# A change to a kernel

A Trainium2 kernel in raw Bass. Each change is traced through the code before it is run; then its result is given, and at the end why.

## The inputs

From the reference program:

~~~python
D_MODEL = 1024
BATCH = 1
SEQ = 1024
DEPTH = 1
GRID_W = 64
CTX_LEN = 256
HEAD_DIM = 64
ATTN_WIDTH = D_MODEL // 2
N_Q_HEADS = ATTN_WIDTH // HEAD_DIM
N_KV_HEADS = N_Q_HEADS // 4
Q_PER_KV = N_Q_HEADS // N_KV_HEADS
KV_WIDTH = N_KV_HEADS * HEAD_DIM
WINDOW = 128
BLOCK = 128
ROPE_BASE = 10000.0
RWKV_WIDTH = D_MODEL // 2
RWKV_HEAD_DIM = 64
RWKV_HEADS = RWKV_WIDTH // RWKV_HEAD_DIM
DECAY_LORA = 32
ICLR_LORA = 32
GATE_LORA = 96
RWKV_IN_WIDTH = 3 * RWKV_WIDTH + DECAY_LORA + ICLR_LORA + GATE_LORA
SHORT_CONV = 3
N_BRANCHES = 2
IN_WIDTH = ATTN_WIDTH + 2 * KV_WIDTH + RWKV_IN_WIDTH + N_BRANCHES * D_MODEL
D_FF = 4 * D_MODEL
N_MOD = 6
NORM_EPS = 1e-6
LNX_EPS = 1e-5 * RWKV_HEAD_DIM
IN_SPLITS = [ATTN_WIDTH, ATTN_WIDTH + KV_WIDTH, ATTN_WIDTH + 2 * KV_WIDTH,
             ATTN_WIDTH + 2 * KV_WIDTH + RWKV_IN_WIDTH]
DEPTH_2 = 2
SGU_HEADS = 4
SGU_HEAD_DIM = 64
SGU_W = SGU_HEADS * SGU_HEAD_DIM
CHUNK = 128
FNET_GROUPS = 4
FNET_GROUP_DIM = 64
V_DIM = 128
def setup_inputs(seed=0):
    out = dict(first_inputs(seed))
    for name, value in second_inputs(seed + 1).items():
        if name != "x":
            out[name + "_2"] = value
    return out
def setup_inputs(seed=0):
    import zlib
    import numpy as np
    out = dict(_drawn_inputs(seed))
    spreads = {}
    factors = {'ctx': 4.329,
     'norm1_g': 3.337,
     'sink': 64.0,
     'decay_w0': 3.139,
     'decay_w2': 3.361,
     'k_k': 8.0,
     'k_a': 2.74,
     'lnx_w': 8.0,
     'lnx_b': 8.0,
     'ctx_2': 7.539,
     'c_ctx_2': 3.0,
     'b_ada_2': 4.355,
     'sgu_norm_2': 8.0,
     'b_sgu_2': 8.0,
     'q_lora_norm_2': 8.0,
     'kv_lora_norm_2': 8.0,
     'q_norm_2': 8.0,
     'k_norm_2': 8.0}
    for name, (base, spread) in spreads.items():
        noise = np.random.default_rng([zlib.crc32(name.encode()), seed]).standard_normal(out[name].shape)
        drawn = base * np.exp(spread * noise) if base else spread * noise
        out[name] = jnp.asarray(drawn.astype(out[name].dtype))
    for name, factor in factors.items():
        out[name] = (out[name] * factor).astype(out[name].dtype)
    return out
~~~

## The kernel

This version passes the check below. Parts that the changes do not touch are left out, as marked.

~~~python
from contextlib import ExitStack
import numpy as np
import concourse.bass as bass
from concourse import mybir
F32 = mybir.dt.float32
I32 = mybir.dt.int32
U32 = mybir.dt.uint32
F32R = mybir.dt.float32r
ALU = mybir.AluOpType
ACT = mybir.ActivationFunctionType
AX = mybir.AxisListType
P = 128
D = 1024
KT = D // P
L = 1024
C = 256
T = L + C
# ... lines 18 to 26 left out
    def __init__(self, nc, name):
        self.nc, self.name, self.sems, self.stack = nc, name, [], ExitStack()
# ... lines 29 to 31 left out
    def sb(self, name, shape, dt=F32, side="left"):
        return self.stack.enter_context(self.nc.sbuf_tensor(f"{self.name}_{name}", shape, dt, side=side))
    def ps(self, name, shape, dt=F32):
        return self.stack.enter_context(self.nc.psum_tensor(f"{self.name}_{name}", shape, dt))
    def sem(self, name):
        self.sems.append(self.nc.alloc_semaphore(name=f"{self.name}_{name}"))
        return self.sems[-1]
    def slots(self, name, n=2):
        return [self.sem(f"{name}{b}") for b in range(n)]
# ... lines 41 to 46 left out
    def __init__(self, eng, sem, i=None, per=0):
        self.eng, self.sem, self.i, self.per, self.n = eng, sem, i, per, 0
# ... lines 49 to 58 left out
        self.nc, self.stack = nc, ExitStack()
# ... lines 60 to 64 left out
    def load(self, eng, *sources):
        self.parts, c = len(sources), 0
        for x in sources:
            eng.dma_start(self.raw[:, :, c:c + x.shape[2]], x).then_inc(self.full, 16)
            c += x.shape[2]
# ... lines 70 to 77 left out
class SplitWeights:
    def __init__(self, nc, s, kt, ps_full, uses, ahead=None):
# ... lines 80 to 90 left out
    def load(self, sp, b, ordinal, source):
        sp.wait_ge(self.split_done[b], ordinal)
        sp.dma_start(self.raw[b], source).then_inc(self.full[b], 16)
# ... lines 94 to 109 left out
    def multiply(self, pe, b, ordinal, rhs, kt, spans, ps, rows=P, ready=None):
# ... lines 111 to 130 left out
class Modulation:
    W = 512
    BLOCK = 4 * W
    ALL = 6 * D // BLOCK
    def __init__(self, nc, s, ident, conds, w_ada, b_ada, mod, banks, ring=None, part=(0, ALL)):
        self.first, self.BLOCKS = part[0], part[1] - part[0]
        self.LOADS = self.BLOCKS * KT
        self.nc, self.ident, self.conds, self.w_ada, self.b_ada = nc, ident, conds, w_ada, b_ada
        self.mod, self.banks = mod, banks
        self.cond_rows, self.silu_sb = s.sb("cond", [2 * KT, P]), s.sb("silu_sb", [P, KT, 32])
        if ring is None:
            room = s.sb("w_ada", [P, 6, self.BLOCK])
            ring = [room[:, e] for e in range(6)]
        self.w, self.ring = ring, len(ring)
# ... lines 145 to 149 left out
    def load_small(self, eng):
# ... lines 151 to 160 left out
    def load(self, eng):
        for e in range(self.LOADS):
            b, k = self.first + e // KT, e % KT
            if e >= self.ring:
                eng.wait_ge(self.w_used[e % self.ring], e // self.ring)
            eng.dma_start(self.w[e % self.ring], self.w_ada[k * P:(k + 1) * P, b * self.BLOCK:(b + 1) * self.BLOCK]
                          ).then_inc(self.w_full[e % self.ring], 16)
    def pad(self, dve):
        self.nc.vector.memset(self.silu_sb[:], 0.0).then_inc(self.padded, 1)
        self.nc.vector.memset(self.rows[:], 0.0).then_inc(self.padded, 1)
    def turn_conds(self, pe):
        pe.wait_ge(self.cond_loaded, 32)
        self.nc.tensor.transpose(self.banks[0][:, 0:2 * KT], self.cond_rows[:], self.ident[0:2 * KT, 0:2 * KT]
                                 ).then_inc(self.cond_turned, 1)
    def silu(self, act):
        act.wait_ge(self.cond_turned, 1)
        act.wait_ge(self.padded, 1)
        self.nc.scalar.activation(self.silu_sb[:, :, 0:2], self.banks[0][:, 0:2 * KT].rearrange("p (j k) -> p k j", j=2),
                                  ACT.Silu).then_inc(self.silu_done, 1)
    def multiply(self, pe, e):
# ... lines 181 to 183 left out
        pe.wait_ge(self.w_full[e % self.ring], 16 * (e // self.ring + 1))
# ... lines 185 to 188 left out
        mm.then_inc(self.w_used[e % self.ring], 1)
    def read_out(self, dve, b):
        e = b * KT + KT - 1
        dve.wait_ge(self.bias_loaded, 128)
        dve.wait_ge(self.w_used[e % self.ring], e // self.ring + 1)
        self.nc.vector.tensor_tensor(self.rows[:, b], self.banks[b], self.rows[:, b], ALU.add).then_inc(self.read, 1)
    def turn(self, pe, b):
        pe.wait_ge(self.read, b + 1)
        for c in range(4):
            tr = self.nc.tensor.transpose(self.banks[b][:, c * P:(c + 1) * P], self.rows[:, b, c * P:(c + 1) * P],
                                          self.ident)
        tr.then_inc(self.turned, 1)
    def put_out(self, dve, b):
        dve.wait_ge(self.turned, b + 1)
        return self.nc.vector.tensor_copy(
            self.mod[:, 16 * (self.first + b):16 * (self.first + b) + 16].rearrange("p (q c) j -> p q c j", c=4),
            self.banks[b].rearrange("p (c q m) -> p q c m", q=4, m=32)[:, :, :, 0:2])
def first_norm(nc, name, ident, x, ctx, g_vec, conds, w_ada, b_ada, mod, h, room, y):
    TT = T // P
    tiles = [(k, t0, n) for t0, n in CHUNKS for k in range(KT)]
    NU = len(tiles)
    RING = 6
    with Stage(nc, name) as s:
        rows = room[:, 0:TT * D].rearrange("p (t d) -> p t d", t=TT)
        ring = [room[:, (TT + 2 * e) * D:(TT + 2 * e + 2) * D] for e in range(2)] + [
            y[:, 2 * e * D:(2 * e + 2) * D] for e in range(2)]
        more = s.sb("ring", [P, RING - len(ring), 2 * D])
        ring += [more[:, e] for e in range(RING - len(ring))]
# ... lines 217 to 224 stand in the diff
        gained, turned, whole_done, hi_done = s.sem("gained"), s.sem("turned"), s.sem("whole"), s.sem("hi")
        lo_done = s.slots("lo")
        biased, g_turned, g_read = s.sem("biased"), s.sem("g_turned"), s.sem("g_read")
# ... lines 228 to 234 left out
        with nc.Block() as block:
            @block.sync
            def _(sp):
                sp.dma_start(g_rows[:], g_vec.rearrange("(k p) -> k p", p=P)).then_inc(g_loaded, 16)
# ... lines 239 to 243 left out
            def _(pool):
                m.load_small(pool)
                for u in own[1]:
                    lo(pool, 1, u)
            @block.scalar
            def _(act):
# ... lines 250 to 257 left out
                for u, (k, t0, n) in enumerate(tiles):
                    act.wait_ge(whole_done, u + 1)
                    nc.scalar.activation(h[0][:, k, t0:t0 + n], whole[:, u % 4, 0:n], ACT.Copy).then_inc(hi_done, 1)
            @block.tensor
            def _(pe):
                def turn(u):
# ... lines 264 to 266 left out
                    for i in range(n // P):
                        t = t0 // P + i
                        mm = nc.tensor.matmul(ph[:, u % 5, i * P:(i + 1) * P], rows[:, t, k * P:(k + 1) * P],
                                              diag[:, t], start=True, stop=True)
# ... lines 271 to 297 stand in the diff
                nc.vector.reciprocal(rs[:], rs[:]).then_inc(inv_done, 1)
                dve.wait_ge(inv_done, 1)
                for t in range(TT):
# ... lines 301 to 303 left out
                m.put_out(dve, 0).then_inc(biased, 1)
                dve.wait_ge(g_read, 1)
# ... lines 306 to 310 left out
                for u, (k, t0, n) in enumerate(tiles):
# ... lines 312 to 316 left out
                    nc.vector.tensor_scalar(whole[:, u % 4, 0:n], ph[:, u % 5, 0:n], gain[:, j, k:k + 1],
                                            mod[:, k:k + 1, j], ALU.mult, ALU.add).then_inc(whole_done, 1)
                    if u and u - 1 in own[0]:
# ... lines 320 to 328 stand in the diff
        self.nc, self.ones, self.ident, self.groups, self.g_vec, self.ss, self.bc = (nc, ones, ident, groups, g_vec,
                                                                                     ss, bc)
        self.spans = [(n, c0, min(512, gr[2] - c0)) for n, gr in enumerate(groups) for c0 in range(0, gr[2], 512)]
        self.first_tile = [sum(w for _, _, w in self.spans[:m]) // P for m in range(len(self.spans))]
        self.TT = sum(w for _, _, w in self.spans) // P
# ... lines 334 to 349 left out
    def load(self, sp):
        if self.g_vec is not None:
            with self.nc.allow_non_contiguous_dma("a vector into columns"):
                sp.dma_start(self.g[:], self.g_vec.rearrange("(k p) -> p k", p=P)).then_inc(self.g_loaded, 16)
# ... lines 354 to 476 left out
        self.nc, self.ident, self.acc, self.gates, self.norm, self.banks = nc, ident, acc, gates, norm, banks
# ... lines 478 to 481 left out
    def load(self, sp):
        for t in range(T // P):
            if t >= 8:
                sp.wait_ge(self.turned, KT)
            sp.dma_start(self.rows[t % 8], self.acc[t * P:(t + 1) * P, :]).then_inc(self.loaded[t], 16)
# ... lines 487 to 517 left out
        ss, bc, pc = s.ps("ss", [P, 512]), s.ps("bc", [P, 2, 512]), s.ps("pc", [P, C // P, KT, P])
        norm = Norm(nc, s, ones, ident, [(xT, 0, L, xT, None, None)], g_vec, ss, bc)
        side = beside(s, [s.ps("side", [P, 512])[:]])
# ... lines 521 to 523 left out
            def _(sp):
                norm.load(sp)
                for t in range(C // P):
                    sp.dma_start(rows[:, t], ctx[t * P:(t + 1) * P, :]).then_inc(row_loaded[t], 16)
            @block.gpsimd
            def _(pool):
                side.load_small(pool)
                side.load(pool)
# ... lines 532 to 567 left out
    TT = L // P
# ... lines 569 to 571 left out
        pg, ps = s.ps("pg", [P, D]), s.ps("ps", [P, 3, D])
# ... lines 573 to 602 left out
            def _(act):
                act.wait_ge(spread, 1)
                nc.scalar.activation(gate_row[:], pg[:], ACT.Copy).then_inc(gate_ready, 1)
            @block.gpsimd
            def _(pool):
                pool.wait_ge(gate_ready, 1)
                for t in range(1, TT, 2):
                    weigh(pool, 1, t)
# ... lines 611 to 626 left out
            def _(sp):
                sp.dma_start(dst[:], dram).then_inc(loaded, 16)
                sp.wait_ge(loaded, 16)
# ... lines 630 to 635 left out
        part = s.sb("part", [P, 2, 512])
        ps = s.ps("ps", [P, 3, 512])
# ... lines 638 to 661 left out
            def _(pool):
                for m in range(2, NT):
                    w.split(pool, m % 2, m // 2, full=32 * (m // 2 + 1) if m < 4 else 80)
# ... lines 665 to 721 left out
        ps = s.ps("ps", [P, 2, 2, 512])
# ... lines 723 to 726 left out
            def _(sp):
                with sp.Fori(0, NT // 2) as i:
                    for b in range(2):
                        w.load(sp, b, i, by_tiles(w_gl)[:, :, bass.ds(i * (2 * P) + b * P, P)])
                ahead.load(sp, *sources)
            @block.gpsimd
            def _(pool):
                with pool.Fori(1, NT // 2) as i:
                    for b in range(2):
                        w.split(pool, b, i)
                ahead.split(pool)
            @block.tensor
            def _(pe):
                with pe.Fori(0, NT // 2) as i:
                    for b in range(2):
                        pe.wait_ge(ps_free[b], i)
                        w.multiply(pe, b, i, h, KT, LAT, ps[:, b])
            @block.vector
            def _(dve):
                for b in range(2):
                    w.first_low(dve, b)
# ... lines 748 to 766 left out
        ps = s.ps("ps", [P, 2, 3, 512])
        cw_loaded, zeroed, tail_conv = s.sem("cw"), s.sem("zeroed"), s.sem("tail")
# ... lines 769 to 790 left out
            def _(pool):
                with pool.Fori(1, 7) as i:
                    for b in range(2):
                        w.split(pool, b, i)
# ... lines 795 to 849 left out
def window_attention(nc, name, cst, ident, qT, kT, v, sink, yT, ahead, source):
# ... lines 851 to 865 left out
    with Stage(nc, name) as s:
# ... lines 867 to 878 left out
        side_done = s.sem("side")
        o_done, turned_out, y_copied, chain_sem = s.sem("o"), s.sem("turned_out"), s.sem("y_copied"), s.sem("chain")
        with nc.Block() as block:
            @block.sync
            def _(sp):
                sp.dma_start(window[:], cst["window"][:, 1]).then_inc(loaded, 16)
                sp.dma_start(sk[:], sink.partition_broadcast(P)).then_inc(loaded, 16)
                ahead.load(sp, source)
            @block.gpsimd
            def _(pool):
                ahead.split(pool)
# ... lines 890 to 982 left out
            def _(dve):
# ... lines 984 to 1032 left out
                for u in range(len(STEPS)):
# ... lines 1034 to 1036 left out
                    if u and u % 4 == 0:
                        copy_out(u // 4 - 1)
                    if u + 2 < len(STEPS):
# ... lines 1040 to 1046 stand in the diff
    with Stage(nc, name) as s:
        kvec, g2 = s.sb("kvec", [P, 4]), s.sb("g2", [96, 512])
# ... lines 1049 to 1055 stand in the diff
                                                        s.sem("spread"), s.sem("keys"))
        g_ready, g_done, g_copied = s.sem("g_ready"), s.sem("g_done"), s.sem("g_copied")
        g_stored = s.slots("g_stored")
        with nc.Block() as block:
            @block.sync
            def _(sp):
# ... lines 1062 to 1077 stand in the diff
                        act.wait_ge(summed, q - 2)
                    nc.scalar.activation(sq[:, q % 3, 0:n], kk[:, m, t0:t0 + n], ACT.Square).then_inc(squared, 1)
                act.wait_ge(clamped, 1)
                nc.scalar.activation(rs[:], rs[:], ACT.Sqrt).then_inc(rooted, 1)
                for m in range(4):
# ... lines 1083 to 1099 stand in the diff
                    for c in range(n // P):
# ... lines 1101 to 1110 stand in the diff
                        pe.wait_ge(keys_done, q - 2)
                    for c in range(n // P):
                        for j in range(2):
                            mm = nc.tensor.matmul(bc[64 * j:64 * j + 64, q % 3, c * P:(c + 1) * P],
# ... lines 1115 to 1134 stand in the diff
                nc.vector.reciprocal(rs[:], rs[:]).then_inc(inv_done, 1)
                for q, (m, t0, n) in enumerate(units):
# ... lines 1137 to 1142 stand in the diff
        self.names, self.since = [x for x in names if x not in late], since
    def at(self, i, *name, ahead=0):
        return self.before(i + ahead) + (self.names if i + ahead < self.since else self.late).index(name) + 1
# ... lines 1146 to 1148 left out
RCH = 64
HALF_E = 0.5 * float(np.exp(-0.5))
def recurrence(nc, name, eye, masks, reset, lora_w, ka, rkv, kk, lora_in, S, y, w):
# ... lines 1152 to 1166 left out
    with Stage(nc, name) as s:
        banks = [s.ps(f"ps{d}", [P, 4, 512]) for d in dirs]
# ... lines 1169 to 1171 left out
        dve_chain, passed = s.slots("dve_chain"), s.sem("passed")
# ... lines 1173 to 1188 left out
        with nc.Block() as block:
            @block.tensor
            def _(pe):
                def lora(i, ahead, q):
# ... lines 1193 to 1204 left out
                def turn(i, final):
# ... lines 1206 to 1352 left out
            def _(dve):
# ... lines 1354 to 1382 left out
                def turn(i, final):
# ... lines 1384 to 1414 left out
                    for c in cs:
                        for d in dirs:
# ... lines 1417 to 1428 left out
                            nc.vector.tensor_tensor(S[:, d], S[:, d], end, ALU.mult).then_inc(dve_done[d], 1)
# ... lines 1430 to 1433 left out
            def _(pool):
                def gates(i, ahead, d):
# ... lines 1436 to 1444 left out
                    nc.gpsimd.tensor_tensor(kn, kn, rkv[:, 4:8, t], ALU.mult).then_inc(pool_ahead[d], 1)
# ... lines 1446 to 1449 left out
                def turn(i, final):
# ... lines 1451 to 1455 left out
                    for d in dirs:
                        nc.gpsimd.tensor_copy(w[d]["v"], rkv[:, 8:12, bass.ds(tokens(i, d), P)]).then_inc(pool_done[d], 1)
                    for lv in range(LEVELS):
                        for d in dirs:
# ... lines 1460 to 1466 left out
                            nc.gpsimd.tensor_tensor(b["lv"][:, lv % 2], b["ab"][:, :, 0],
                                                    masks[:, d, lv].unsqueeze(1).to_broadcast([P, 8, RCH]), ALU.mult
                                                    ).then_inc(pool_done[d], 1)
# ... lines 1470 to 1483 stand in the diff
                lwa=[2, 4, P], e=[2, 4, P], en=[4, P], end=[4, 2], kr=[4, 2, 2, RCH], bn=[2, 4, P], v=[4, P],
# ... lines 1485 to 1529 stand in the diff
    LNX_EPS = 1e-5 * 64
    NU = len(units)
    with Stage(nc, name) as s:
        vec_rows, vec = s.sb("vec_rows", [16, P]), s.sb("vec", [P, 6, 4])
        lora_w = s.sb("lora_w", [65, 2, 512])
# ... lines 1535 to 1538 left out
        pm, pb, pa = s.ps("pm", [P, 512]), s.ps("pb", [P, 512]), s.ps("pa", [P, 2, 512])
        ss = s.ps("ss", [P, 4 * NU, 2])
        vec_loaded, loaded, zeroed, g_loaded, vec_done = (s.sem("vec_loaded"), s.sem("loaded"), s.sem("zeroed"),
                                                          s.slots("g_loaded", 4), s.sem("vec"))
# ... lines 1543 to 1552 left out
        side = beside(s, [px[:, b] for b in range(3)])
        bc = [pm[:], pb[:], pa[:, 0], pa[:, 1]]
# ... lines 1555 to 1558 left out
        with nc.Block() as block:
            @block.gpsimd
            def _(pool):
                nc.gpsimd.memset(lora_w[:], 0.0).then_inc(zeroed, 1)
# ... lines 1563 to 1576 left out
            def _(sp):
                for j, v in enumerate((k_a, r_k.rearrange("h k -> (h k)"), lnx_w, lnx_b)):
                    sp.dma_start(vec_rows[4 * j:4 * j + 4], v.rearrange("(k p) -> k p", p=P)).then_inc(vec_loaded, 16)
                sp.dma_start(ones64[:], cst["ones64"]).then_inc(loaded, 16)
                sp.wait_ge(zeroed, 1)
                for d in range(2):
                    sp.dma_start(lora_w[32:64, d], iclr_a2[d]).then_inc(loaded, 16)
                    sp.dma_start(lora_w[64:65, d], iclr_a0[d:d + 1]).then_inc(loaded, 16)
                def part(dram, q):
# ... lines 1586 to 1588 left out
                for q in range(4):
                    sp.dma_start(g[:, q], part(g_dram, q)).then_inc(g_loaded[q], 16)
                ya.load(sp)
                for q in range(4, NU):
                    sp.wait_ge(done, q - 3)
                    sp.dma_start(g[:, q % 4], part(g_dram, q)).then_inc(g_loaded[q % 4], 16)
# ... lines 1595 to 1715 left out
        ps = s.ps("ps", [P, 2, len(spans), 512])
# ... lines 1717 to 1721 left out
            def _(sp):
                w.load(sp, 1, 0, source(1))
                with sp.Fori(1, tiles // 2) as i:
                    for b in range(2):
                        w.load(sp, b, i, source(i * 2 + b))
            @block.gpsimd
            def _(pool):
                with pool.Fori(1, tiles // 2) as i:
                    for b in range(2):
                        w.split(pool, b, i)
# ... lines 1732 to 1765 left out
        for x, gate, t0, n in parts:
# ... lines 1767 to 1771 left out
class BranchAhead:
    def __init__(self, nc, name, dram, mats):
        self.stack, self.dram, self.mats = ExitStack(), dram, mats
        self.room = self.stack.enter_context(nc.sbuf_tensor(name, [P, 4, L], F32, side=RIGHT))
        self.w = self.stack.enter_context(nc.sbuf_tensor(name + "_w", [P, 2, 4, P], F32, side=RIGHT))
        self.loaded = nc.alloc_semaphore(name=name + "_loaded")
    def load(self, sp):
        sp.dma_start(self.room[:], by_tiles(self.dram)).then_inc(self.loaded, 16)
        for j in range(2):
            sp.dma_start(self.w[:, j], by_tiles(self.mats[j])[:, :, 0:P]).then_inc(self.loaded, 16)
# ... lines 1782 to 1788 left out
        part = s.sb("part", [P, 2, L])
        rows = s.sb("rows", [P, 4, D])
        ps = s.ps("ps", [P, 2, 4, 512])
# ... lines 1792 to 1893 left out
        ps = s.ps("ps", [P, 2, 2, 512])
        ss, bc = s.ps("ss", [P, 512]), s.ps("bc", [P, 2, 512])
# ... lines 1896 to 1921 left out
            def _(pool):
                tiles(pool, lambda b, q, i: w.split(pool, b, up_no(q, i)),
                      lambda b, q, i: w.split(pool, b, down_no(q, i)))
# ... lines 1925 to 2003 left out
        ss = s.sb("ss", [P, rows])
        groups = [(*gr[:3], h, *gr[4:]) for gr in groups]
        bank = s.ps("bank", [P, 8, 512])
        ps, pv = bank[:, 0:6].rearrange("p (a c) t -> p a c t", a=2), bank[:, 6:8]
# ... lines 2008 to 2039 left out
            def _(pool):
                for m in range(len(TILES) + 2):
                    w.split(pool, m % 2, m // 2, full=16 * (m // 2 + 1) + (16 if m in (7, 9) else 0))
# ... lines 2043 to 2141 left out
        self.nc, self.ones, self.ident, self.parts, self.rs, self.sq, self.ss = nc, ones, ident, parts, rs, sq, ss
        self.units = [(i, t0, n) for i, (_, _, _, _, spans) in enumerate(parts) for t0, n in spans]
        self.first = [sum(n for _, _, n in self.units[:u]) // P for u in range(len(self.units))]
        TT = sum(n for _, _, n in self.units) // P
# ... lines 2146 to 2170 left out
        for i, (_, _, width, _, _) in enumerate(self.parts):
# ... lines 2172 to 2180 left out
    def enter(self, s, bc):
        self.bc, self.g = bc, s.sb("norm_g", [P, len(self.parts), 2])
        self.loaded, self.spread, self.done = s.sem("norm_loaded"), s.sem("norm_spread"), s.sem("norm_done")
    def load(self, sp):
        with self.nc.allow_non_contiguous_dma("a vector into columns"):
            for i, (_, tiles, _, vec, _) in enumerate(self.parts):
                sp.dma_start(self.g[:, i, 0:tiles], vec.rearrange("(k p) -> p k", p=P)).then_inc(self.loaded, 16)
    def spreads(self, pe):
        for u, (_, _, n) in enumerate(self.units):
# ... lines 2190 to 2208 left out
        self.nc, self.ident, self.uT, self.vn, self.mixT, self.pT, self.pz = nc, ident, uT, vn, mixT, pT, pz
# ... lines 2210 to 2224 left out
    def turn(self, pe):
        pe.wait_ge(self.loaded, 96)
        for h in range(4):
            tr = self.nc.tensor.transpose(self.pT[:, h * P:(h + 1) * P], self.wr[:, h], self.ident)
        tr.then_inc(self.turned, 1)
# ... lines 2230 to 2255 left out
        self.nc, self.cst, self.fT, self.mixT, self.sines = nc, cst, fT, mixT, sines
        self.pz, self.pm, self.py, self.pmid = pz, pm, py, pmid
# ... lines 2258 to 2281 left out
        for q, (t0, n, h, _) in enumerate(self.HT):
# ... lines 2283 to 2287 left out
        for q, (t0, n, h, _) in enumerate(self.HT):
# ... lines 2289 to 2304 left out
        for q, (_, _, h, _) in enumerate(self.HT):
# ... lines 2306 to 2313 left out
        for q, (_, _, h, _) in enumerate(self.HT):
# ... lines 2315 to 2340 left out
        for q, (_, _, h, _) in enumerate(self.HT):
# ... lines 2342 to 2345 left out
        py, sines = self.py, self.sines
        for q, (t0, n, h, _) in enumerate(self.HT):
# ... lines 2348 to 2358 left out
        gate = TokenGate(nc, s, ident, *gate_of, bank[:, 3], bank[:, 4:6])
# ... lines 2360 to 2362 left out
            def _(sp):
                norms.load(sp)
                gate.load(sp)
                four.load(sp)
                load_ahead(sp)
# ... lines 2368 to 2377 left out
            def _(act):
                gate.copy(act)
                four.keep(act)
                four.keep_sines(act)
            @block.vector
            def _(dve):
                norms.scale(dve)
                four.fold_even(dve)
                gate.apply(dve)
                four.write(dve)
            @block.gpsimd
            def _(pool):
                four.fold_odd(pool)
# ... lines 2391 to 2400 left out
    columns = [0] + [sum(x[2] for x in units[:e]) // P for e in part_end]
# ... lines 2402 to 2413 left out
        raw, side = s.sb("raw", [P, 2, W]), s.sb("side", [P, 2, W])
# ... lines 2415 to 2421 left out
        ss = [bank[:, 6 + j, 0:2 * (columns[j + 1] - columns[j])].rearrange("p (c h) -> p c h", h=2) for j in range(2)]
# ... lines 2423 to 2426 left out
                                                       s.sem("side"), s.sem("rope_out"))
# ... lines 2428 to 2633 left out
def attend(nc, name, ident, q_nope, q_rope, k_nope, k_rope, v, q0, blocks, k0, mixT, ahead=None, source=None):
# ... lines 2635 to 2642 left out
    with Stage(nc, name) as s:
# ... lines 2644 to 2653 left out
        with nc.Block() as block:
            @block.sync
            def _(sp):
                if ahead is not None:
                    ahead.load(sp, source)
            @block.gpsimd
            def _(pool):
                if ahead is not None:
                    ahead.split(pool)
# ... lines 2663 to 2719 left out
            def _(act):
                for u in range(len(PAIRS)):
# ... lines 2722 to 2725 left out
                    for j in heads:
                        if nt > SPLIT:
# ... lines 2728 to 2730 left out
                            nc.scalar.activation(probT[:, j, SPLIT:nt], pS[:, j, SPLIT * P:NK].rearrange(
                                "p (k t) -> p k t", t=P), ACT.Copy).then_inc(copied_a[j], 1)
# ... lines 2733 to 2776 left out
def col(mod, n, j=0):
    return mod[:, n * KT:(n + 1) * KT, j]
def first_mixers(nc, cst, ident, ones, a, scratch, mod, next_mod, branches):
    w_in = a["w_in"][0]
    c_rw = WQ + 2 * WKV
    def sb(stack, name, shape, dt=F32):
        return stack.enter_context(nc.sbuf_tensor(name, shape, dt))
    y = branches.enter_context(nc.sbuf_tensor("y", [P, 4, L], F32, side=RIGHT))
    with ExitStack() as recur:
        lora_in = sb(recur, "lora_in", [65, T])
        rkv = sb(recur, "rkv", [P, 12, T])
        with ExitStack() as with_h:
            lora_a, lora_b = flat(y[:])[:, 0:T], flat(y[:])[0:32, T:2 * T]
# ... lines 2790 to 2797 left out
            project_qkv(nc, "qkv", cst, ident, h, w_in, qT, kT, v, flat(y[:]), ahead)
            ahead = WeightsAhead(nc, "rkv_first", KT)
            window_attention(nc, "window", cst, ident, qT, kT, v, a["sink"][0], y, ahead, cols[:, :, c_rw:c_rw + P])
            project_rwkv(nc, "rkv", h, w_in[:, c_rw:c_rw + WRW], a["conv_w"][0], rkv, lora_a, lora_b, ahead, y[:],
# ... lines 2802 to 2811 stand in the diff
                           lambda *args: Modulation(nc, args[0], ident, (a["c_2"][0], a["c_ctx_2"]), a["w_ada_2"][0],
                                                    a["b_ada_2"][0], next_mod, *args[1:]))
    return y, ya
def first_rest(nc, ident, ones, a, scratch, mod, xT, y, ya, branches):
    def sb(stack, name, shape, dt=F32):
        return stack.enter_context(nc.sbuf_tensor(name, shape, dt))
# ... lines 2818 to 2833 left out
def choose_tokens(nc, name, ones, ident, norm_groups, w_router, groups, idx, gain, quarter_idx, h_dram, acc_dram,
                  load_ahead, beside=None):
# ... lines 2836 to 2843 left out
    with Stage(nc, name) as s:
# ... lines 2845 to 2854 left out
        ps = s.ps("ps", [P, 2, KT, P])
        norm = Norm(nc, s, ones, ident, norm_groups, None, ps[:, 0, 0:4].rearrange("p k t -> p (k t)"),
                    pT[:].rearrange("p (b t) -> p b t", b=3))
        row_turned, row_copied, row_stored = s.sem("row_turned"), s.sem("row_copied"), s.slots("row_stored")
        zero_set, zero_stored = s.sem("zero_set"), s.sem("zero_stored")
        side = None if beside is None else beside(s, [pT[:, b * 512:(b + 1) * 512] for b in range(3)])
# ... lines 2861 to 2886 left out
            def _(pool):
                nc.gpsimd.memset(zero[:], 0.0).then_inc(zero_set, 1)
                if side is not None:
                    side.load_small(pool)
                    side.load(pool)
# ... lines 2892 to 3027 left out
class ExpertWeights:
    PIECES = KT // 2
    def __init__(self, nc, name, w_gate, w_up):
        self.stack, self.mats = ExitStack(), (w_gate, w_up)
        self.room = self.stack.enter_context(nc.sbuf_tensor(name + "_room", [P, self.PIECES, 2, 1024], F32, side=RIGHT))
        self.full = [nc.alloc_semaphore(name=f"{name}_full{c}") for c in range(self.PIECES)]
# ... lines 3034 to 3036 left out
    def load(self, sp, e, c):
        for j, w in enumerate(self.mats):
            sp.dma_start(self.room[:, c, :, j * FE:(j + 1) * FE],
                         w[e].rearrange("(k p) f -> p k f", p=P)[:, 2 * c:2 * c + 2]).then_inc(self.full[c], 16)
# ... lines 3041 to 3325 left out
    def sb(stack, name, shape, dt=F32, side="left"):
        return stack.enter_context(nc.sbuf_tensor(nm + name, shape, dt, side=side))
# ... lines 3328 to 3383 left out
    scratch = {name: nc.dram_tensor("s_" + name, shape, F32, kind="Internal").ap()
               for name, shape in (("gates", (2 * D, L)), ("g", (512, L)), ("ya", (512, L)),
                                   ("h", (T, D)), ("acc", (T, D)))}
    with ExitStack() as stack:
        def sb(name, shape):
            return stack.enter_context(nc.sbuf_tensor(name, shape, F32))
        ident, ones = sb("ident", [P, P]), sb("ones", [P, P])
        mod, mods = sb("mod", [P, 6 * KT, 2]), [sb("mod2_0", [P, 6 * KT, 2])]
# ... lines 3392 to 3435 left out
    masks = np.zeros((2, 8, 64, 64), f)
    for lv in range(6):
        b = 1 << lv
        masks[0, lv] = (i // b % 2 == 1) & (j // b == i // b - 1)
    masks[0, 6], masks[0, 7] = j < i, j <= i
    masks[1] = masks[0].transpose(0, 2, 1)
# ... lines 3442 to 3462 left out
    arrays, a, cst = {}, {}, {}
# ... lines 3464 to 3474 left out
~~~

## The check

Each version is built for the chip and then run in the instruction-level simulator with its race detector on. The run must end, and the outputs must be finite and agree with the reference within bounds. A version can fail by a data race, a semaphore race, a deadlock, NaN or inf, wrong values, a read of memory that it has not written, or a refusal by the build. The simulator fills memory that was never written with NaN and refuses most reads of bytes that still belong to an earlier tile.

## Change 1, to the kernel above

~~~diff
--- before.py
+++ after.py
@@ -217,8 +217,8 @@
         g_rows, g, gain = s.sb("g_rows", [KT, P]), s.sb("g", [P, KT]), s.sb("gain", [P, 2, KT])
         sq, rs, diag = s.sb("sq", [P, D]), s.sb("rs", [P, TT]), s.sb("diag", [P, TT, P])
         whole = s.sb("whole", [P, 4, 512])
-        pm, ph = s.ps("pm", [P, 3, 512]), s.ps("ph", [P, 5, 512])
-        m = Modulation(nc, s, ident, conds, w_ada, b_ada, mod, [pm[:, b] for b in range(3)], ring)
+        pm, ph = s.ps("pm", [P, 2, 512]), s.ps("ph", [P, 5, 512])
+        m = Modulation(nc, s, ident, conds, w_ada, b_ada, mod, [pm[:, 0]], ring, part=(0, 1))
         g_loaded, row_loaded = s.sem("g"), s.slots("row", TT)
         squared, mean_done, rooted, inv_done, diag_done = (s.sem("squared"), s.sem("mean"), s.sem("rooted"),
                                                            s.sem("inv"), s.sem("diag"))
@@ -271,27 +271,19 @@
                     mm.then_inc(turned, 1)
                 m.turn_conds(pe)
                 pe.wait_ge(g_loaded, 16)
-                nc.tensor.transpose(pm[:, 2, 0:KT], g_rows[:], ident[0:KT, 0:KT]).then_inc(g_turned, 1)
+                nc.tensor.transpose(pm[:, 1, 0:KT], g_rows[:], ident[0:KT, 0:KT]).then_inc(g_turned, 1)
                 for e in range(KT):
                     m.multiply(pe, e)
                 m.turn(pe, 0)
                 pe.wait_ge(diag_done, 1)
                 pe.wait_ge(g_read, 1)
-                e = KT
                 for u in range(NU):
                     turn(u)
-                    if u >= 5 and u % 2:
-                        m.multiply(pe, e)
-                        e += 1
-                for e in range(e, m.LOADS):
-                    m.multiply(pe, e)
-                for b in range(1, m.BLOCKS):
-                    m.turn(pe, b)
             @block.vector
             def _(dve):
                 m.pad(dve)
                 dve.wait_ge(g_turned, 1)
-                nc.vector.tensor_copy(g[:], pm[:, 2, 0:KT]).then_inc(g_read, 1)
+                nc.vector.tensor_copy(g[:], pm[:, 1, 0:KT]).then_inc(g_read, 1)
                 dve.wait_ge(squared, TT)
                 nc.vector.tensor_scalar(rs[:], rs[:], 1.0 / D, EPS, ALU.mult, ALU.add).then_inc(mean_done, 1)
                 dve.wait_ge(rooted, 1)
@@ -320,9 +312,6 @@
                         lo(dve, 0, u - 1)
                 if NU - 1 in own[0]:
                     lo(dve, 0, NU - 1)
-                for b in range(1, m.BLOCKS):
-                    m.read_out(dve, b)
-                    m.put_out(dve, b)
 class Norm:
     PAIRS = KT // 2
     def __init__(self, nc, s, ones, ident, groups, g_vec, ss, bc, work=None):
@@ -1040,7 +1029,52 @@
                         maxima(u + 2)
                 outputs(len(STEPS) - 1)
                 copy_out(NB - 1)
-def prepare_recurrence(nc, name, cst, ident, rkv, lora_a, lora_b, k_k, gate_g2, kk, lora_in, g_dram):
+class RecurrenceConstants:
+    def __init__(self, nc, name, stack):
+        def sb(x, shape, dt=F32):
+            return stack.enter_context(nc.sbuf_tensor(f"{name}_{x}", shape, dt))
+        self.nc = nc
+        self.masks = sb("masks", [P, 2, 8, RCH], mybir.dt.bfloat16)
+        self.eye = sb("eye", [P, RCH])
+        self.reset = sb("reset", [P, 512], mybir.dt.bfloat16)
+        self.lora_w = sb("lora_w", [65, 2, 2, 512])
+        self.ka = sb("ka", [P, 2, 4])
+        self.S = sb("S", [P, 2, 4, RCH])
+    def enter(self, s):
+        self.masks32 = s.sb("masks32", [P, 2, 8, RCH])
+        self.ka_loaded, self.lora_loaded, self.mask_loaded = s.sem("ka"), s.sem("lora"), s.sem("mask")
+        self.zeroed, self.started, self.eye_loaded = s.sem("zeroed"), s.sem("started"), s.sem("eye")
+    def start(self, pool):
+        self.nc.gpsimd.memset(self.lora_w[:], 0.0).then_inc(self.started, 1)
+    def load(self, sp, cst, decay_w0, decay_w2, iclr_a0, iclr_a2, k_a):
+        with self.nc.allow_non_contiguous_dma("a vector into columns"):
+            sp.dma_start(self.ka[:, 0], k_a.rearrange("(k p) -> p k", p=P)).then_inc(self.ka_loaded, 16)
+        sp.dma_start(self.masks32[:], cst["masks"]).then_inc(self.mask_loaded, 16)
+        for h in range(2):
+            sp.dma_start(self.eye[64 * h:64 * h + 64], cst["ident"][0:64, 0:64]).then_inc(self.eye_loaded, 16)
+        sp.wait_ge(self.started, 1)
+        for d in range(2):
+            sp.dma_start(self.lora_w[0:32, d, 0], decay_w2[d]).then_inc(self.lora_loaded, 16)
+            sp.dma_start(self.lora_w[32:64, d, 1], iclr_a2[d]).then_inc(self.lora_loaded, 16)
+            sp.dma_start(self.lora_w[64:65, d, 0], decay_w0[d:d + 1]).then_inc(self.lora_loaded, 16)
+            sp.dma_start(self.lora_w[64:65, d, 1], iclr_a0[d:d + 1]).then_inc(self.lora_loaded, 16)
+    def landed(self, sp):
+        sp.wait_ge(self.lora_loaded, 128)
+        sp.wait_ge(self.eye_loaded, 32)
+    def reset_states(self, dve):
+        nc = self.nc
+        nc.vector.memset(self.reset[:], 1.0).then_inc(self.zeroed, 1)
+        nc.vector.memset(self.S[:], 0.0)
+        dve.wait_ge(self.zeroed, 1)
+        nc.vector.memset(self.reset[:].rearrange("p (a t) -> p a t", t=RCH)[:, :, 0:1], 0.0)
+    def derive(self, dve):
+        nc = self.nc
+        dve.wait_ge(self.ka_loaded, 16)
+        nc.vector.tensor_scalar(self.ka[:, 1], self.ka[:, 0], -1.0, 1.0, ALU.mult, ALU.add)
+        dve.wait_ge(self.mask_loaded, 16)
+        nc.vector.tensor_copy(self.masks[:], self.masks32[:])
+def prepare_recurrence(nc, name, cst, ident, rkv, lora_a, lora_b, k_k, gate_g2, kk, lora_in, g_dram, consts, vectors,
+                       beside, y):
     units = [(m, t0, n) for m in range(4) for t0, n in CHUNKS]
     TT = T // P
     first = [m * TT + t0 // P for m, t0, _ in units]
@@ -1049,7 +1083,11 @@
         pick = s.sb("pick", [P, 2])
         sq, rs = s.sb("sq", [P, 3, 512]), s.sb("rs", [P, 4 * TT, 2])
         hg, gout = s.sb("hg", [96, L]), s.sb("gout", [P, 2, L])
-        ss, bc, pg = s.ps("ss", [P, 4 * TT, 2]), s.ps("bc", [P, 3, 512]), s.ps("pg", [P, 2, 2, 512])
+        ss, bc, pg = s.ps("ss", [P, 4 * TT, 2]), s.ps("bc", [P, 3, 512]), s.ps("pg", [P, 2, 512])
+        pm = s.ps("pm", [P, 2, 512])
+        consts.enter(s)
+        side = beside(s, [pm[:, b] for b in range(2)])
+        lora_read = s.sem("lora_read")
         loaded, scaled, squared, summed, picked = (s.sem("loaded"), s.sem("scaled"), s.sem("squared"),
                                                    s.sem("summed"), s.sem("picked"))
         clamped, rooted, inv_done, spread, keys_done = (s.sem("clamped"), s.sem("rooted"), s.sem("inv"),
@@ -1062,16 +1100,27 @@
                 with nc.allow_non_contiguous_dma("a vector into columns"):
                     sp.dma_start(kvec[:], k_k.rearrange("(k p) -> p k", p=P)).then_inc(loaded, 16)
                 sp.dma_start(g2[:], gate_g2).then_inc(loaded, 16)
+                consts.load(sp, cst, *vectors)
                 for m in range(4):
                     sp.wait_ge(g_copied, m + 1)
                     sp.dma_start(g_dram[m * P:(m + 1) * P, :], gout[:, m % 2]).then_inc(g_stored[m % 2], 16)
                 for b in range(2):
                     sp.wait_ge(g_stored[b], 32)
+                consts.landed(sp)
+            @block.gpsimd
+            def _(pool):
+                consts.start(pool)
+                side.load_small(pool)
+                side.load(pool)
+                pool.wait_ge(g_ready, 1)
+                pool.wait_ge(lora_read, 2)
+                nc.gpsimd.memset(y, 0.0)
             @block.scalar
             def _(act):
                 nc.scalar.activation(hg[0:64, :], lora_a[64:128, 0:L], ACT.Sigmoid)
                 nc.scalar.activation(hg[64:96, :], lora_b[0:32, 0:L], ACT.Sigmoid).then_inc(g_ready, 1)
-                nc.scalar.activation(lora_in[0:32, :], lora_a[0:32, :], ACT.Tanh)
+                nc.scalar.activation(lora_in[0:32, :], lora_a[0:32, :], ACT.Tanh).then_inc(lora_read, 1)
+                side.silu(act)
                 for q, (m, t0, n) in enumerate(units):
                     act.wait_ge(scaled, q + 1)
                     if q >= 3:
@@ -1083,17 +1132,18 @@
                     act.wait_ge(g_done, m + 1)
                     if m >= 2:
                         act.wait_ge(g_stored[m % 2], 16)
-                    nc.scalar.activation(gout[:, m % 2], pg[:, m % 2].rearrange("p c t -> p (c t)"), ACT.Copy
+                    nc.scalar.activation(gout[:, m % 2], pg[:].rearrange("p c t -> p (c t)"), ACT.Copy
                                          ).then_inc(g_copied, 1)
             @block.tensor
             def _(pe):
                 def gate(m):
-                    if m >= 2:
-                        pe.wait_ge(g_copied, m - 1)
+                    if m:
+                        pe.wait_ge(g_copied, m)
                     for c in range(2):
-                        mm = nc.tensor.matmul(pg[:, m % 2, c], g2[:, m * P:(m + 1) * P], hg[:, c * 512:(c + 1) * 512],
+                        mm = nc.tensor.matmul(pg[:, c], g2[:, m * P:(m + 1) * P], hg[:, c * 512:(c + 1) * 512],
                                               start=True, stop=True)
                     mm.then_inc(g_done, 1)
+                side.turn_conds(pe)
                 pe.wait_ge(picked, 1)
                 for q, (m, t0, n) in enumerate(units):
                     pe.wait_ge(squared, q + 1)
@@ -1101,10 +1151,12 @@
                         mm = nc.tensor.matmul(ss[:, first[q] + c], sq[:, q % 3, c * P:(c + 1) * P], pick[:],
                                               start=True, stop=True)
                     mm.then_inc(summed, 1)
+                    if q % 3 == 2:
+                        side.multiply(pe, q // 3)
                 pe.wait_ge(loaded, 32)
                 pe.wait_ge(g_ready, 1)
                 gate(0)
-                gate(1)
+                e = 4
                 pe.wait_ge(inv_done, 1)
                 for q, (m, t0, n) in enumerate(units):
                     if q >= 3:
@@ -1115,20 +1167,30 @@
                                                   rs[:, first[q] + c, j:j + 1].to_broadcast([P, 64]), ident,
                                                   start=True, stop=True, tile_position=(0, 64 * j))
                     mm.then_inc(spread, 1)
-                    if q in (3, 6):
+                    if q in (2, 5, 8):
                         gate(q // 3 + 1)
+                    if q % 2:
+                        side.multiply(pe, e)
+                        e += 1
+                for e in range(e, side.LOADS):
+                    side.multiply(pe, e)
+                    if e == KT + 1:
+                        side.turn(pe, 0)
+                side.turn(pe, 1)
             @block.vector
             def _(dve):
                 for j in range(2):
                     nc.vector.memset(pick[64 * j:64 * j + 64, 1 - j:2 - j], 0.0)
                     last = nc.vector.memset(pick[64 * j:64 * j + 64, j:j + 1], 1.0)
                 last.then_inc(picked, 1)
+                side.pad(dve)
                 dve.wait_ge(loaded, 32)
                 for m, t0, n in units:
                     nc.vector.tensor_scalar(kk[:, m, t0:t0 + n], rkv[:, 4 + m, t0:t0 + n], kvec[:, m:m + 1], None,
                                             ALU.mult).then_inc(scaled, 1)
-                nc.vector.tensor_copy(lora_in[32:64, :], lora_a[32:64, :])
+                nc.vector.tensor_copy(lora_in[32:64, :], lora_a[32:64, :]).then_inc(lora_read, 1)
                 nc.vector.memset(lora_in[64:65, :], 1.0)
+                consts.reset_states(dve)
                 dve.wait_ge(summed, len(units))
                 nc.vector.tensor_scalar(rs[:], ss[:], 1e-24, None, ALU.max).then_inc(clamped, 1)
                 dve.wait_ge(rooted, 1)
@@ -1137,6 +1199,10 @@
                     dve.wait_ge(spread, q + 1)
                     nc.vector.tensor_tensor(kk[:, m, t0:t0 + n], kk[:, m, t0:t0 + n], bc[:, q % 3, 0:n], ALU.mult
                                             ).then_inc(keys_done, 1)
+                consts.derive(dve)
+                for b in range(2):
+                    side.read_out(dve, b)
+                    side.put_out(dve, b)
 class Order:
     def __init__(self, names, late=(), since=0):
         self.late = names
@@ -1470,14 +1536,8 @@
                         if lv >= LEVELS - 2 and not final:
                             gates(i, 1, lv - (LEVELS - 2))
                 all_turns(pool, prepare, turn)
-def run_recurrences(nc, name, cst, ident, rkv, kk, lora_in, decay_w0, decay_w2, iclr_a0, iclr_a2, k_a, y):
+def run_recurrences(nc, name, consts, rkv, kk, lora_in, y):
     with Stage(nc, name) as s:
-        masks = s.sb("masks", [P, 2, 8, RCH], mybir.dt.bfloat16)
-        eye = s.sb("eye", [P, RCH])
-        reset = s.sb("reset", [P, 512], mybir.dt.bfloat16)
-        lora_w = s.sb("lora_w", [65, 2, 2, 512])
-        ka = s.sb("ka", [P, 2, 4])
-        S = s.sb("S", [P, 2, 4, RCH])
         w = []
         for d in range(2):
             t = {n: s.sb(f"{n}{d}", [P, *shape]) for n, shape in dict(
@@ -1485,45 +1545,8 @@
                 ab=[8, 2, RCH], an=[8, 2, RCH], tok=[3, 8, RCH], lv=[2, 8, RCH], x=[2, 8, RCH],
                 t=[8, RCH]).items()}
             w.append({n: x[:] for n, x in t.items()})
-        with Stage(nc, name + "_init") as s2:
-            masks32 = [w[d]["ab"].rearrange("p s q i -> p (s q i)")[:, 0:512].rearrange("p (l i) -> p l i", i=64)
-                       for d in range(2)]
-            ka_loaded, lora_loaded, mask_loaded = s2.sem("ka"), s2.sem("lora"), s2.slots("mask")
-            zeroed, started = s2.sem("zeroed"), s2.sem("started")
-            eye_loaded = s2.sem("eye")
-            with nc.Block() as block:
-                @block.gpsimd
-                def _(pool):
-                    nc.gpsimd.memset(lora_w[:], 0.0).then_inc(started, 1)
-                @block.sync
-                def _(sp):
-                    with nc.allow_non_contiguous_dma("a vector into columns"):
-                        sp.dma_start(ka[:, 0], k_a.rearrange("(k p) -> p k", p=P)).then_inc(ka_loaded, 16)
-                    for d in range(2):
-                        sp.dma_start(masks32[d], cst["masks"][:, d]).then_inc(mask_loaded[d], 16)
-                    for h in range(2):
-                        sp.dma_start(eye[64 * h:64 * h + 64], cst["ident"][0:64, 0:64]).then_inc(eye_loaded, 16)
-                    sp.wait_ge(started, 1)
-                    for d in range(2):
-                        sp.dma_start(lora_w[0:32, d, 0], decay_w2[d]).then_inc(lora_loaded, 16)
-                        sp.dma_start(lora_w[32:64, d, 1], iclr_a2[d]).then_inc(lora_loaded, 16)
-                        sp.dma_start(lora_w[64:65, d, 0], decay_w0[d:d + 1]).then_inc(lora_loaded, 16)
-                        sp.dma_start(lora_w[64:65, d, 1], iclr_a0[d:d + 1]).then_inc(lora_loaded, 16)
-                    sp.wait_ge(lora_loaded, 128)
-                    sp.wait_ge(eye_loaded, 32)
-                @block.vector
-                def _(dve):
-                    nc.vector.memset(reset[:], 1.0).then_inc(zeroed, 1)
-                    dve.wait_ge(zeroed, 1)
-                    nc.vector.memset(reset[:].rearrange("p (a t) -> p a t", t=RCH)[:, :, 0:1], 0.0)
-                    nc.vector.memset(S[:], 0.0)
-                    nc.vector.memset(y[:], 0.0)
-                    dve.wait_ge(ka_loaded, 16)
-                    nc.vector.tensor_scalar(ka[:, 1], ka[:, 0], -1.0, 1.0, ALU.mult, ALU.add)
-                    for d in range(2):
-                        dve.wait_ge(mask_loaded[d], 16)
-                        nc.vector.tensor_copy(masks[:, d], masks32[d])
-        recurrence(nc, name + "_all", eye[:], masks, reset[:], lora_w, ka, rkv, kk, lora_in, S, y, w)
+        c = consts
+        recurrence(nc, name + "_all", c.eye[:], c.masks, c.reset[:], c.lora_w, c.ka, rkv, kk, lora_in, c.S, y, w)
 def recurrence_outputs(nc, name, cst, ident, rkv, lora_in, iclr_a0, iclr_a2, k_a, r_k, lnx_w, lnx_b, g_dram, y, ya,
                        beside):
     units = [(m, c) for m in range(4) for c in range(2)]
@@ -2802,10 +2825,13 @@
                          scratch["ya"])
         with ExitStack() as with_k:
             kk = sb(with_k, "kk", [P, 4, T])
+            consts = RecurrenceConstants(nc, "rec", with_k)
             prepare_recurrence(nc, "keys", cst, ident, rkv, lora_a, lora_b, a["k_k"][0], a["gate_g2"][0], kk, lora_in,
-                               scratch["g"])
-            run_recurrences(nc, "rec", cst, ident, rkv, kk, lora_in, a["decay_w0"][0], a["decay_w2"][0],
-                            a["iclr_a0"][0], a["iclr_a2"][0], a["k_a"][0], y)
+                               scratch["g"], consts, [a[x][0] for x in ("decay_w0", "decay_w2", "iclr_a0", "iclr_a2",
+                                                                        "k_a")],
+                               lambda s, banks: Modulation(nc, s, ident, (a["c"][0], a["c_ctx"]), a["w_ada"][0],
+                                                           a["b_ada"][0], mod, banks, part=(1, 3)), y[:])
+            run_recurrences(nc, "rec", consts, rkv, kk, lora_in, y)
         ya = BranchAhead(nc, "ya", scratch["ya"], (a["w_branch_attn"][0], a["w_branch_rwkv"][0]))
         recurrence_outputs(nc, "rec_out", cst, ident, rkv, lora_in, a["iclr_a0"][0], a["iclr_a2"][0], a["k_a"][0],
                            a["r_k"][0], a["lnx_w"][0], a["lnx_b"][0], scratch["g"], y, ya,
~~~

### Trace

1. Hunks, in order.
 - first_norm setup: `pm` goes from 3 banks to 2, and Modulation gets `[pm[:, 0]]` with `part=(0, 1)`.
 - first_norm tensor: the g transpose moves from bank 2 to bank 1 of `pm`. The multiplies from e = KT on and the turns of blocks 1 and 2 go.
 - first_norm vector: the copy of g reads bank 1. Then read_out and put_out of blocks 1 and 2 go.
 - `RecurrenceConstants` is new: masks, eye, reset, lora_w, ka, S, a staging `masks32`, and six semaphores.
 - prepare_recurrence: `pg` goes from [P,2,2,512] to [P,2,512], `pm` [P,2,512] is new, and so are `side` and `lora_read`.
 - Its queues: sync loads constants; gpsimd loads the side weights and clears `y`; scalar adds `side.silu`; tensor gets side multiplies and turns, and gate calls at q = 2, 5, 8; vector gets pad, constants, read_out and put_out.
 - run_recurrences loses its init stage. The caller builds `consts` and a Modulation with `part=(1, 3)`.

2. Does `part` give the right sizes? `self.first, self.BLOCKS = part[0], part[1] - part[0]`. First_norm has first 0, BLOCKS 1 and LOADS 8. The side instance has first 1, BLOCKS 2 and LOADS 16. ALL is 6*1024/2048 = 3, so blocks 0, 1 and 2 are all covered. In put_out, block b goes to mod columns 16*(first+b) onward: 0–15, then 16–31 and 32–47. All 48 columns get a writer.

3. Does first_norm still finish? Loads e = 6, 7 wait for `w_used[0]` and `w_used[1]` at 1, given by multiplies 0 and 1. The tensor queue runs multiplies 0..7 and then `m.turn(pe, 0)`. The vector queue's `m.put_out(dve, 0)` remains; its read_out sits in unprinted lines that the diff leaves alone. The g transpose uses bank 1, apart from the modulation's bank 0. The removed turns and the removed read_out calls went together, so no wait is orphaned here.

4. PSUM in prepare_recurrence: `ss` holds 40*2 fp32 = 320 bytes, so one bank; `bc` 3, `pg` 2, `pm` 2. That makes 8, the same as 1 + 3 + 4 before. With `pg` single, gate(m) for m ≥ 1 waits `g_copied` ≥ m, meaning the scalar copy of gate m-1 has completed. That orders the reuse.

5. Could the clearing of `y` overwrite lora data still being read? `lora_a, lora_b = flat(y[:])[:, 0:T], flat(y[:])[0:32, T:2 * T]`, so they lie in `y`. The readers are two Sigmoids (the second increments `g_ready`), the Tanh (`lora_read`) and the vector copy (`lora_read`). The Trainium skill gives ScalarE's queue as strict FIFO, and the Tanh follows both Sigmoids. The pool waits for `g_ready` 1 and `lora_read` 2, so both incrementers of `lora_read` are needed and no single one meets it. The memset is behind every reader.

6. Do the constants arrive before use? `lora_w` is cleared by the pool, `started` gates the small loads, and 8 loads of 16 give 128 in `landed`. `eye` gets 32. `masks32` is one DMA, `mask_loaded` 16, waited for in `derive` before the copy. `ka` waits for 16. `S` and `reset` are written on the vector queue, and the second reset memset waits for `zeroed`. The recurrence runs in a later stage. These hold.

7. Start of the side work. The vector's `side.pad` comes after `picked`, before any wait. The pool loads conds, the tensor queue runs `side.turn_conds` (`cond_loaded` 32), and the scalar's `side.silu` waits for `cond_turned` and `padded`. No cycle shows here; the insides of load_small and the first lines of multiply are left out.

8. Now the order of multiplies on the tensor queue. `units` has 4*len(CHUNKS) members. The line of CHUNKS is left out, but T = 1280 and the tiles are 512 wide at most, so at least three chunks are needed. The first loop's `if q % 3 == 2: side.multiply(pe, q // 3)` followed by `e = 4` needs exactly four such q, which gives 12 units. First loop: q = 2, 5, 8, 11 issue e = 0, 1, 2, 3.

9. Second loop, q = 0..11, `if q % 2`: q = 1 issues e = 4, q = 3 issues 5, q = 5 issues 6, q = 7 issues 7, q = 9 issues 8, q = 11 issues 9. On leaving the loop e = 10. Loads keep up: load 15 needs `w_used[3]` ≥ 2, which multiply 9 gives. The gates at q = 2, 5, 8 wait for g_copied 1, 2, 3; the scalar copies for these depend on `g_done` and, from m = 2, on `g_stored`, which sync provides. This loop drains.

10. Tail: `for e in range(e, side.LOADS):` is range(10, 16), so e takes 10, 11, 12, 13, 14, 15. Inside stands `if e == KT + 1: side.turn(pe, 0)`, with KT + 1 = 9. Is 9 ever met there? It was consumed at q = 11, outside the loop that has the test. So `side.turn(pe, 0)` is never issued, and the queue arrives at `side.turn(pe, 1)`.

11. What waits on the missing turn? `turn(pe, 1)` begins with `pe.wait_ge(self.read, 2)`. The vector runs `side.read_out(dve, 0)`: it waits for `w_used[7 % 6]` = slot 1 at 7//6+1 = 2, met by multiplies 1 and 7, and `read` becomes 1. Then `side.put_out(dve, 0)` waits for `self.turned` ≥ 1. `turned` rises only in `turn`. The second read_out, which would bring `read` to 2, lies behind that wait. The tensor queue needs read = 2 and has 1; the vector queue needs turned = 1 and has 0. Neither can move, on any schedule.

12. Could another chunk count escape? With 16 units, e would end at 12, also past 9, so a larger count does not reach it either. Fewer than 12 units cannot cover 1280 columns in 512-wide pieces.

13. SBUF growth: the side ring is 6*2048*4 = 48 KiB and `masks32` 4 KiB. The total cannot be formed, since other resident tensors are left out; the printed ones (rkv 60 KiB, kk 20, y 16 and the rest) leave room under about 208 KiB.

14. Weighing: the clearing of `y`, the PSUM count and the constants all close. The mutual wait of steps 10 and 11 is certain in the keys stage, before any output is made. The forecast is a deadlock between the tensor and vector queues, with a refusal over space a distant second.

Verdict before the run: it deadlocks (chance of passing: 3 in 100).

### Result

The version deadlocked.

~~~text
DeadlockException: Deadlock detected!
simulate(): machine quiescent with 14 timeline(s) still parked — deadlock:
  Core 0: PE waits for DVE, DVE waits for PE.
  The program has branches, so an instruction said to be still to come may never run.
  Core 0: PE is stuck at I-4416 (Matmult, kernel.py:198): keys_mod_read (Sem123) is 1 and must be >= 2. DVE I-4486 (TensorTensor, kernel.py:194) would add 1, but comes 2 instructions after I-4483, where DVE is stuck.
  Core 0: DVE is stuck at I-4483 (TensorCopy, kernel.py:203): keys_mod_turned (Sem124) is 0 and must be >= 1. PE I-4419 (Matmult, kernel.py:198) would add 1, but comes 3 instructions after I-4416, where PE is stuck.
  Core 0: SP is stuck at I-4501 (EventSemaphore): barrier_Pool_Activation_PE_DVE_SP_release (Sem97) is 0 and must be >= 1. PL I-4504 (EventSemaphore, just before kernel.py:43) would add 4, but comes 1 instruction after I-4503, where PL is stuck; 46 more instructions would add 
~~~

## Trying a fix

Step 10 found it and step 11 traced the wait: PE I-4416 in `side.turn(pe, 1)` sees `keys_mod_read` at 1, needing 2, while DVE I-4483 in `side.put_out(dve, 0)` sees `keys_mod_turned` at 0, needing 1. A repair must issue turn 0 from a tail pass that runs.

~~~diff
--- before.py
+++ after.py
@@ -1175,5 +1175,5 @@
                 for e in range(e, side.LOADS):
                     side.multiply(pe, e)
-                    if e == KT + 1:
+                    if e == KT + 2:
                         side.turn(pe, 0)
                 side.turn(pe, 1)
~~~

The tail starts at e = 10, which is KT + 2, so turn 0 is issued once. Its wait for `read` at 1 needs multiply 7, already issued, and `keys_done` after all spreads; then `turned` becomes 1, and multiply 15 lets `read` reach 2. No space or semaphore count changes. The remaining risk lies in the later stages, which the deadlock kept from running: a race over the moved constants, `y` or `mod` could still show. Chance of passing: 85 in 100.

The patched version passed the check.

The pass confirms that both queues now get through the keys stage and that the later stages run clean in the simulator; the patched version was not run on a chip. The patch cures the fault: turn 0 is issued once, with multiplies 11 to 15 still behind it, and every part of the change is kept. The sentence that a repair must issue turn 0 from a tail pass asks too much: by the printed code, `side.turn(pe, 0)` could also stand just before the tail, or between the tail and `side.turn(pe, 1)` (neither was run).

## Why change 1 failed

The rule is that each engine runs its own stream, and a wait passes only if the increments it counts can be issued without that wait passing first. It comes from the code and the message, and the Trainium skill's page on debugging hangs names unsatisfiable waits as a cause. Before the change, `for b in range(1, m.BLOCKS):` issued those turns after the last multiply, with no test of a counter. A chip would hang too (not run).

The trace in hindsight. Steps 8 to 11 decided it, and they hold. The chunk count in step 8 rested on a left-out line and was inferred from `e = 4`; step 12 shows that a larger count does not rescue the test. The room estimate in step 13 rested on left-out allocations. The patched version, with only the tail constant altered, passed, which settles, for the simulator, the doubts closed in steps 3 to 6 and the space in step 13.

To carry over. When work is issued from a shared counter in several loops and a tail tests that counter for equality, compute the counter's value on entry to the tail and check that the tested value is among those the tail still takes; otherwise the tail never issues the tied signal.
